# A change to a kernel

A Trainium2 kernel in raw Bass. Each change is traced through the code before it is run; then its result is given, and at the end why.

## The inputs

From the reference program:

~~~python
D_MODEL = 1024
BATCH = 1
SEQ = 1024
DEPTH = 2
GRID_W = 64
CTX_LEN = 256
HEAD_DIM = 64
N_FREQ = HEAD_DIM // 4
RET_HEADS = 4
SWA_Q_HEADS = 8
SWA_KV_HEADS = 2
GDN_HEADS = 4
RET_W = RET_HEADS * HEAD_DIM
SWA_W = SWA_Q_HEADS * HEAD_DIM
SWA_KV_W = SWA_KV_HEADS * HEAD_DIM
GDN_W = GDN_HEADS * HEAD_DIM
MIX_W = RET_W + SWA_W + GDN_W
IN_W = 4 * RET_W + SWA_W + 2 * SWA_KV_W + 4 * GDN_W + 4 * GDN_HEADS
WINDOW = 128
Q_BLOCK = 128
RET_CHUNK = 64
GDN_CHUNK = 64
CONV_W = 3
D_FF = ((8 * D_MODEL + 3 * 256 - 1) // (3 * 256)) * 256
ROPE_BASE = 10000.0
EPS = 1e-6
NEG_INF = -1e30
N_MOD = 6
kernel_name = 'hybrid_parallel_heads_dit_block'
_drawn_inputs = setup_inputs
def setup_inputs(seed: int = 0) -> dict:
    key = jax.random.key(seed)
    ks = jax.random.split(key, 20)
    def nrm(k, shape, scale):
        return jax.random.normal(k, shape, jnp.float32) * scale
    dt = jnp.exp(jax.random.uniform(ks[15], (DEPTH, 2, GDN_HEADS), jnp.float32,
                                    minval=np.log(1e-3), maxval=np.log(1e-1)))
    return {
        'x': nrm(ks[0], (BATCH, SEQ, D_MODEL), 1.0),
        'c': nrm(ks[1], (BATCH, D_MODEL), 1.0),
        'ctx': nrm(ks[2], (BATCH, CTX_LEN, D_MODEL), 1.0),
        'c_ctx': nrm(ks[3], (D_MODEL,), 1.0),
        'ada_w': nrm(ks[4], (DEPTH, D_MODEL, N_MOD * D_MODEL), 0.5 * D_MODEL ** -0.5),
        'ada_b': nrm(ks[5], (DEPTH, N_MOD * D_MODEL), 0.02),
        'norm_mix_w': 1.0 + nrm(ks[6], (DEPTH, D_MODEL), 0.02),
        'norm_ffn_w': 1.0 + nrm(ks[7], (DEPTH, D_MODEL), 0.02),
        'w_in': nrm(ks[8], (DEPTH, D_MODEL, IN_W), D_MODEL ** -0.5),
        'ret_rate': 5.0 + jnp.arange(RET_HEADS, dtype=jnp.float32) + nrm(ks[9], (DEPTH, 2, RET_HEADS), 0.1),
        'ret_norm_w': 1.0 + nrm(ks[10], (DEPTH, RET_W), 0.02),
        'swa_sinks': nrm(ks[11], (DEPTH, SWA_Q_HEADS), 1.0),
        'gdn_conv_w': nrm(ks[12], (DEPTH, CONV_W, 3 * GDN_W), CONV_W ** -0.5),
        'gdn_a_log': jnp.log(jax.random.uniform(ks[13], (DEPTH, 2, GDN_HEADS), jnp.float32,
                                                minval=1.0, maxval=16.0)),
        'gdn_dt_bias': dt + jnp.log(-jnp.expm1(-dt)),
        'gdn_norm_w': 1.0 + nrm(ks[14], (DEPTH, HEAD_DIM), 0.02),
        'w_out': nrm(ks[16], (DEPTH, MIX_W, D_MODEL), MIX_W ** -0.5),
        'w_ffn_in': nrm(ks[17], (DEPTH, D_MODEL, 2 * D_FF), D_MODEL ** -0.5),
        'w_ffn_out': nrm(ks[18], (DEPTH, D_FF, D_MODEL), D_FF ** -0.5),
        'final_norm_w': 1.0 + nrm(ks[19], (D_MODEL,), 0.02),
    }
def setup_inputs(seed=0):
    import zlib
    import numpy as np
    out = dict(_drawn_inputs(seed))
    spreads = {}
    factors = {'norm_mix_w': 7.427,
     'norm_ffn_w': 6.519,
     'ret_norm_w': 8.0,
     'swa_sinks': 8.0,
     'gdn_norm_w': 8.0,
     'final_norm_w': 2.833}
    for name, (base, spread) in spreads.items():
        noise = np.random.default_rng([zlib.crc32(name.encode()), seed]).standard_normal(out[name].shape)
        drawn = base * np.exp(spread * noise) if base else spread * noise
        out[name] = __import__('jax').numpy.asarray(drawn.astype(out[name].dtype))
    for name, factor in factors.items():
        out[name] = (out[name] * factor).astype(out[name].dtype)
    return out
~~~

## The kernel

This version passes the check below. Parts that the changes do not touch are left out, as marked.

~~~python
from contextlib import ExitStack
import numpy as np
import concourse.bass as bass
from concourse import mybir
ALU = mybir.AluOpType
ACT = mybir.ActivationFunctionType
AX = mybir.AxisListType
F32 = mybir.dt.float32
F32R = mybir.dt.float32r
P = 128
DM = 1024
KC = DM // P
CTX, LAT = 256, 1024
TOK = CTX + LAT
TILES = TOK // P
DEPTH = 2
HD = 64
RH, SH, GH = 4, 8, 4
IN_W = 2832
GROUPS, GW = 6, IN_W // 6
DFF = 2816
FC = DFF // P
NMOD = 6
EPS = 1e-6
# ... lines 25 to 33 stand in the diff
    return R0 + 1 + t * P + (t >= 2)
def token_slices(lo):
    full = [(0, 256), (256, 512), (768, 512)]
    return full if lo == 0 else full[1:]
class Stage:
# ... lines 39 to 43 left out
    def sb(self, name, shape, dt=F32):
        return self.mem.enter_context(self.nc.sbuf_tensor(f"{self.name}_{name}", shape, dt))
    def ps(self, name, shape, dt=F32):
        return self.mem.enter_context(self.nc.psum_tensor(f"{self.name}_{name}", shape, dt))
# ... lines 48 to 56 left out
def beside_scan(layer):
    return [(layer, 2, 3)] if layer + 1 < DEPTH else [(layer, 2, 2)]
def beside_gate(layer):
    return [(layer, 5, 1), (layer + 1, 0, 2)] if layer + 1 < DEPTH else [(layer, 4, 2)]
class Modulation:
    def __init__(self, nc, st, alloc, parts, cs, ada_w, ada_b, norms, ident, mods, first=None):
        self.parts, self.cs, self.ada_w, self.ada_b, self.norms, self.ident, self.mods = parts, cs, ada_w, ada_b, norms, ident, mods
# ... lines 64 to 82 left out
        for layer, first, n in self.parts:
# ... lines 84 to 88 left out
        at = 0
        for i, (layer, first, n) in enumerate(self.parts):
# ... lines 91 to 95 left out
        layer, col = self.half_of(i)
# ... lines 97 to 135 left out
    def gpsimd_begin(self, pool):
        pool.tensor_copy(self.pick, self.ident[:, 0:2]).then_inc(self.picked, 1)
        for quarter in range(1, 4):
            pool.wait_ge(self.picked, quarter)
            pool.tensor_tensor(self.pick, self.pick, self.ident[:, 32 * quarter:32 * quarter + 2], ALU.add).then_inc(self.picked, 1)
    def gpsimd_end(self, pool):
        pool.wait_ge(self.small_in, self.smalls)
        pool.wait_ge(self.cols_out, 1)
        at = 0
        for i, (layer, first, n) in enumerate(self.parts):
# ... lines 146 to 148 left out
            pool.tensor_tensor(mod[:, first * KC:(first + n) * KC, :], self.product[:, here, :],
                               self.bias[:, here].unsqueeze(2).broadcast_to([P, n * KC, 2]), ALU.add).then_inc(self.mod_done, 1)
        pool.wait_ge(self.mod_done, len(self.parts))
        for j, (i, turn) in enumerate(self.scales):
            mod, amix, affn = self.mods[self.parts[i][0]]
            out = amix if turn == 1 else affn
            pool.tensor_scalar(out[:], mod[:, turn * KC:(turn + 1) * KC, :], 1.0, None, ALU.add).then_inc(self.plus_one, 1)
# ... lines 156 to 158 left out
def modulation(nc, parts, cs, ada_w, ada_b, norms, ident, mods, x, x_in, x_landed):
    with Stage(nc, "ada") as st:
        m = Modulation(nc, st, lambda name, shape: st.sb(name, [P] + shape)[:], parts, cs, ada_w, ada_b, norms, ident, mods)
# ... lines 162 to 189 left out
def normed(nc, st, x, scale, mod, shift0, lo, hi_t, lo_t, ones, eps, bufs=None, ms=None, x_landed=None):
# ... lines 191 to 198 left out
    def act_norm(act, between=None):
# ... lines 200 to 210 left out
        def round_(s, k):
            t0, n = slices[s]
            v = 1 if t0 < CTX else 0
# ... lines 214 to 233 left out
    def dve_norm(dve):
        def scale_one(i):
            s, k = i // KC, i % KC
            t0, n = slices[s]
            v = 1 if t0 < CTX else 0
# ... lines 239 to 246 left out
        def rest(i):
            s, k = i // KC, i % KC
            t0, n = slices[s]
            v = 1 if t0 < CTX else 0
            dve.wait_ge(rounded, i + 1)
            dve.scalar_tensor_tensor(lo_t[:, k, t0:t0 + n], scaled[i % 2][:, 0:n], mod[:, shift0 + k, v:v + 1],
                                     hi_t[:, k, t0:t0 + n].bitcast(F32), ALU.add, ALU.subtract).then_inc(h_ready, 1)
# ... lines 254 to 264 left out
def normed_from(nc, st, x, total, scale, mod, shift0, lo, hi_t, lo_t, ones, eps, ident, scaled, spread, sums):
# ... lines 266 to 279 left out
    def act_norm(act, first=None, second=None):
# ... lines 281 to 285 left out
        for s, (t0, n) in enumerate(slices):
            v = 1 if t0 < CTX else 0
# ... lines 288 to 293 left out
    def dve_norm(dve, first=None, second=None):
# ... lines 295 to 297 left out
        for s, (t0, n) in enumerate(slices):
            g, each = tiles(s), [P, n // P, P]
            dve.scalar_tensor_tensor(total[:, t0:t0 + n].rearrange("p (g n) -> p g n", n=P), ident.unsqueeze(1).broadcast_to(each), float(DM),
# ... lines 301 to 303 left out
        def scale_one(i):
            s, k = i // KC, i % KC
            t0, n = slices[s]
            v = 1 if t0 < CTX else 0
# ... lines 308 to 315 left out
        for i in range(parts):
            s, k = i // KC, i % KC
            t0, n = slices[s]
            v = 1 if t0 < CTX else 0
# ... lines 320 to 322 left out
            dve.scalar_tensor_tensor(lo_t[:, k, t0:t0 + n], scaled[i % 2][:, 0:n], mod[:, shift0 + k, v:v + 1],
                                     hi_t[:, k, t0:t0 + n].bitcast(F32), ALU.add, ALU.subtract).then_inc(h_ready, 1)
# ... lines 325 to 327 left out
class Squares:
# ... lines 329 to 339 left out
    def gather(self, dve, m, s):
        t0, n = self.slices[s]
        i = m * len(self.slices) + s
        j = i - len(self.slices)
        if m:
            dve.wait_ge(self.squared, i + 1)
# ... lines 346 to 352 stand in the diff
        w_hi = st.sb("w_hi", [P, KC, 512], F32R)[:, :, 0:GW]
        w_lo = st.sb("w_lo", [P, KC, 512], F32R)[:, :, 0:GW]
        raw = st.sb("raw", [P, KC, GW])
        out = st.sb("out", [P, NO, GW])
        acc = [st.ps(f"acc{b}", [P, 512]) for b in range(NA)]
        b_s, b_D, b_g, b_h, b_k = [st.ps(f"b_{n}", [P, 512]) for n in "sDghk"]
        side = st.sb("side", [P, 3840 - TOK])
        kept = st.sb("kept", [P, TOK]) if total is None else total
        room = x[:].rearrange("p k n -> p (k n)")
        taken = {"x": 0, "side": 0, "kept": 0}
        def carve(where, shape):
            n = int(np.prod(shape))
            at = taken[where]
            taken[where] = at + n
            flat = {"x": room, "side": side[:], "kept": kept[:]}[where][:, at:at + n]
            if len(shape) == 1:
                return flat
            names = "abc"[:len(shape)]
            return flat.rearrange(f"p ({' '.join(names)}) -> p {' '.join(names)}", **dict(zip(names[:-1], shape[:-1])))
        slices = token_slices(0)
        scaled_n = [carve("side", [512]) for _ in range(2)]
        if total is None:
            sq_n = [carve("side", [512]) for _ in range(2)]
# ... lines 376 to 379 left out
        taken["side"] = taken["kept"] = 0
        pr, before, after = [[carve("x", [768]) for _ in range(2)] for _ in range(3)]
# ... lines 382 to 384 left out
        qg = carve("side", [2, 4, 64])
        khT, qhT = carve("side", [2, P]), carve("side", [2, P])
        nk, lt = carve("kept", [512]), carve("kept", [8, 64])
        gv = carve("kept", [256])
        kt2, at2 = carve("side", [2, 256]), carve("side", [2, 256])
        gqd = carve("side", [2, 2, P])
# ... lines 391 to 401 left out
        psum_done, copied_a, copied_d, stored = st.sem("psum_done"), st.sem("copied_a"), st.sem("copied_d"), [st.sem(f"stored{b}") for b in range(NO)]
# ... lines 403 to 407 left out
        mat = lambda m: mats[:, m, :]
        B4 = [P, 2, 4, 64]
        heads = lambda ap, n: ap.rearrange("p (h e) -> p h e", h=n)
# ... lines 411 to 418 stand in the diff
        def by_scalar(q):
            return q >= SOLVE - 1 or q % 2 == 0
        count_a = [sum(by_scalar(i) for i in range(q)) for q in range(SLOTS + 1)]
        count_d = [q - count_a[q] for q in range(SLOTS + 1)]
# ... lines 423 to 429 left out
        NB = 2 * TILES * GH
# ... lines 431 to 433 left out
        prod = [xs(4), side[0:NB, 0:2048].rearrange("p (s c j) -> p s c j", s=2, c=32)]
# ... lines 435 to 437 left out
        def substitute(eng, d, step):
# ... lines 439 to 444 left out
            row = xt[d][:, :, cols, r].unsqueeze(3).broadcast_to([NB, 2, n_c, n_a])
            n_col = n_in[d][:, :, r, behind].unsqueeze(2).broadcast_to([NB, 2, n_c, n_a])
            share = prod[d][:, :, 0:n_c, 0:n_a]
            eng.tensor_tensor(share, row, n_col, ALU.mult).then_inc(multiplied, 1)
            eng.wait_ge(multiplied, step + 1)
            eng.tensor_tensor(xt[d][:, :, cols, behind], xt[d][:, :, cols, behind], share, ALU.subtract).then_inc(summed, 1)
        with nc.Block() as block:
            @block.sync
            def _(sp):
# ... lines 454 to 456 left out
                def weights(g):
                    for k in range(KC):
                        if g:
                            sp.wait_ge(w_split, g * KC)
                        sp.dma_start(raw[:, k, :], w_in[layer, k * P:(k + 1) * P, g * GW:(g + 1) * GW]).then_inc(w_landed[k], 16)
                def rows_stored(q):
                    wait(stored[q % NO], stores_of(q % NO, q))
                def loads(j):
                    u, row = j % 2, row_of(j)
# ... lines 466 to 469 left out
                        for q in (s["ca"], s["cb"]):
                            wait(q, j - 1)
                    sp.dma_start(pr[u], proj[row:row + P, G_Q:G_Q + 768]).then_inc(in_main[u], 16)
# ... lines 473 to 479 stand in the diff
                def keep(phase, j):
                    to = pack[j]
# ... lines 482 to 502 left out
                weights(0)
                if x_copy is not None:
# ... lines 505 to 512 stand in the diff
                            rows_stored(i)
                        for t0, t1 in ((0, 2), (2, TILES)):
                            sp.dma_start(ab[:, t0:t1, :], proj[row_of(t0):row_of(t0) + (t1 - t0) * P, G_A:G_A + 16].rearrange("(t p) n -> p t n", p=P)).then_inc(s["in_gates"], 16)
                    if q == base(0) - 3:
# ... lines 517 to 520 left out
                    for j in range(TILES):
                        if q == base(j) - 3:
# ... lines 523 to 525 left out
                    if q == SOLVE:
# ... lines 527 to 540 left out
                for b in range(NO):
                    sp.wait_ge(stored[b], stores_of(b, SLOTS - 1))
# ... lines 543 to 546 left out
            def _(act):
                def split_hi(g):
                    for k in range(KC):
                        act.wait_ge(w_landed[k], g * 16 + 16)
# ... lines 551 to 557 stand in the diff
                    if q >= NO:
                        act.wait_ge(stored[q % NO], stores_of(q % NO, q - NO))
                    act.activation(out[:, q % NO, :], acc[q % NA][:, 0:GW], ACT.Copy).then_inc(copied_a, 1)
# ... lines 561 to 570 left out
                def part(phase, j):
# ... lines 572 to 579 left out
                    if phase == 0:
                        got("cb"); spent("sq", "kh", "qh", "gv")
                        act.activation(cv, pr[u], ACT.Silu).then_inc(s["cv"], 1)
# ... lines 583 to 597 left out
                    if phase == 4:
                        got("turned_d")
                        if j:
                            act.wait_ge(s["o_feat"], j * 16)
# ... lines 602 to 608 stand in the diff
                        part(phase, j)
                    if t == TILES - 1 and g + 1 < GROUPS:
                        split_hi(g + 1)
# ... lines 612 to 614 left out
            def _(pool):
# ... lines 616 to 645 left out
                for q in range(SLOTS):
                    for j in range(TILES):
                        if q == base(j) - 1:
# ... lines 649 to 661 left out
            def _(dve):
# ... lines 663 to 666 left out
                def copy(q):
                    dve.wait_ge(psum_done, q + 1)
                    if q >= NO:
                        dve.wait_ge(stored[q % NO], stores_of(q % NO, q - NO))
                    dve.tensor_copy(out[:, q % NO, :], acc[q % NA][:, 0:GW]).then_inc(copied_d, 1)
                over_tiles = lambda ap8: ap8.unsqueeze(1).broadcast_to([P, TILES, 8])
                def gates():
                    dve.wait_ge(s["in_gates"], 32)
                    dve.wait_ge(s["set_in"], 16)
                    dve.tensor_tensor(xa[:], ab[:, :, 0:8], over_tiles(dtb), ALU.add).then_inc(s["xa"], 1)
# ... lines 677 to 682 left out
                    dve.tensor_scalar(b1[:], be[:], 1.0, None, ALU.add).then_inc(s["b1"], 1)
# ... lines 684 to 686 left out
                    dve.scalar_tensor_tensor(xl[:], xa[:], 0.0, xl[:], ALU.max, ALU.add).then_inc(s["sp"], 1)
# ... lines 688 to 692 left out
                def part(phase, j):
# ... lines 694 to 701 left out
                    if phase == 0:
# ... lines 703 to 707 left out
                        dve.tensor_tensor(pr[u], pr[u], cw[:, 1, :], ALU.mult).then_inc(s["c1"], 1)
                        got("c1", "c0")
                        dve.tensor_tensor(pr[u], pr[u], before[u], ALU.add).then_inc(s["ca"], 1)
                        got("ca", "c2")
                        dve.tensor_tensor(pr[u], pr[u], after[u], ALU.add).then_inc(s["cb"], 1)
                    if phase == 1:
                        got("sq"); spent("rt")
                        dve.tensor_reduce(ss[:], heads(sq, 8), AX.X, ALU.add).then_inc(s["ss"], 1)
# ... lines 716 to 725 left out
                        dve.tensor_tensor(heads(kh, 4), heads(cv[:, 256:512], 4), rn[:, 4:8].unsqueeze(2).broadcast_to([P, 4, 64]), ALU.mult).then_inc(s["kh"], 1)
                        spent("qg")
                        dve.scalar_tensor_tensor(heads(qh, 4), heads(cv[:, 0:256], 4), 0.125, rn[:, 0:4].unsqueeze(2).broadcast_to([P, 4, 64]),
# ... lines 729 to 735 left out
                    if phase == 4:
# ... lines 737 to 741 left out
                        for to, name, o in ((lt.rearrange("p (d h) n -> p d h n", d=2), "lt", 0), (four(at2), "at", 128)):
                            for d in range(2):
                                for odd, bank in ((0, b_h), (1, b_k)):
                                    src = bank[:, 256 * odd + o:256 * odd + o + 128].rearrange("p (h n) -> p h n", h=2)
                                    last = dve.tensor_tensor(to[:, d, odd::2, :], src, de[:, d, odd::2, :], ALU.mult)
# ... lines 747 to 753 stand in the diff
                        part(phase, j)
                    if t == TILES - 1 and g + 1 < GROUPS:
                        split_lo(g + 1)
                    if not by_scalar(q):
                        copy(q)
                begin_solve(dve, 0)
                LATE = 12
                for step in range(31):
                    if step == LATE:
                        split_lo(GROUPS - 1)
                    substitute(dve, 0, step)
# ... lines 765 to 777 stand in the diff
                        for a, b, i in ((h_hi, w_hi, 0), (h_lo, w_hi, 1), (h_hi, w_lo, 2)):
                            mm = pe.matmul(acc[q % NA][:, 0:GW], a[:, k, tok], b[:, k, :], start=(k == 0 and i == 0), stop=(k == KC - 1 and i == 2))
                        if t == TILES - 1 and k < KC - 1:
                            mm.then_inc(w_used, 1)
                    mm.then_inc(psum_done, 1)
                def part(phase, j):
# ... lines 784 to 806 left out
                    if phase == 3:
# ... lines 808 to 812 left out
                        for odd, bank, name in ((0, b_h, "prod_e"), (1, b_k, "prod_o")):
# ... lines 814 to 825 left out
                for q in range(SLOTS):
# ... lines 827 to 862 left out
def ffn(nc, layer, x, lo, units, mod, affn, ones, eps, ident, total):
# ... lines 864 to 869 left out
    with Stage(nc, f"ffn{layer}") as st:
# ... lines 871 to 879 left out
        act_norm, pe_norm, dve_norm, h_ready = normed_from(nc, st, x, total, affn, mod, 3 * KC, lo, h_hi, h_lo, ones, eps, ident, halves,
# ... lines 881 to 954 left out
        def dve_down(dve, n, b, m0, each, last):
            behind = None
            for u in range(2):
                for e in range(each):
                    i, use = e % 2, b + u * (each // 2) + e // 2
                    m = m0 + (u * each + e)
                    for s, (t0, ln) in enumerate(slices):
                        v = 1 if t0 < CTX else 0
                        dve.wait_ge(full[i][s], use + 1)
                        xs = x[:, bass.ds(m, 1), t0:t0 + ln].rearrange("p a n -> p (a n)")
                        dve.scalar_tensor_tensor(xs, bank[i][s][:, 0:ln], mod[:, bass.ds(m + 5 * KC, 1), v], xs,
                                                 ALU.mult, ALU.add).then_inc(free[i][s], 1)
# ... lines 967 to 1033 left out
def constants():
# ... lines 1035 to 1048 left out
    for axis, at in enumerate((pos // 64, pos % 64)):
        ang = (at.astype(np.float32)[:, None] * freqs).reshape(8, P, 16)
        c, s = np.cos(ang), np.sin(ang)
# ... lines 1052 to 1058 left out
def meet(nc, layer, proj, rope, small, mats, ksteps, qsteps, pack, inv, feat, tot, us, swq, swk, t0, k_raw, q_first, early):
    with Stage(nc, f"met{layer}") as st:
        dual = lambda n, shape: [st.sb(f"{n}{u}", shape) for u in range(2)]
# ... lines 1062 to 1064 left out
        NR = 3
        OFFS = [(0, 0, 1), (0, 2, 3), (1, 1, 0), (1, 3, 2)]
        quarter = lambda b: slice(32 * b, 32 * b + 32)
        inner = lambda b: slice(32 * (b % 2), 32 * (b % 2) + 32)
        chunks = [slice(HD * c, HD * c + HD) for c in range(2)]
# ... lines 1070 to 1076 stand in the diff
        sm, lg, kd, qd = st.sb("sm", [P, 3, 8]), st.sb("lg", [P, 8]), st.sb("kd", [P, 2, RH]), st.sb("qd", [P, 2, 2, P])
        one = st.sb("one", [P, 1])
        gt, cd = st.sb("gt", [P, TILES, 2, 2, 2, 2]), st.sb("cd", [P, 2, 2, 2])
        far, keep, eg = st.sb("far", [P, 2, P]), st.sb("keep", [P, 2, P]), st.sb("eg", [P, 2, 4, P])
        b_r, b_q, b_k = [st.ps(f"b_{n}", [P, 512]) for n in "rqk"]
# ... lines 1082 to 1085 left out
        s = signals(st, """set_in const lnready lgn expo decays keys_in in0 in1 in2 rot swapped rotated rv rk turned_r turned_q turned_k
            ftr ftf ftb sqT skT o_pack0 o_pack1 o_feat0 o_feat1 passed handed totals_in fars egs cds kept masked cdhs gths""")
        dist, side_of = mats[:, C_DIST, :], lambda a: slice(64 * a, 64 * a + 64)
        ins = [s[f"in{u}"] for u in range(NR)]
        o_pack, o_feat = ([s[f"{n}{u}"] for u in range(2)] for n in ("o_pack", "o_feat"))
# ... lines 1091 to 1097 stand in the diff
                def wait(q, v):
                    sp.wait_ge(q, v)
                    sp.sem_inc(s["passed"], 1)
# ... lines 1101 to 1108 left out
                def turn_loads(t):
                    u, row = t % NR, row_of(t)
                    if t >= NR:
# ... lines 1112 to 1118 stand in the diff
                    for q in ("rk", "rv"):
                        wait(s[q], t + 1)
# ... lines 1121 to 1133 left out
                for t in range(TILES):
                    if t + NR < TILES:
                        turn_loads(t + NR)
# ... lines 1137 to 1152 left out
            def _(pe):
# ... lines 1154 to 1160 left out
                def turn_first(t):
                    got(t, "rotated"); spent(t, "ftf", "ftb", "ftr")
                    for c in range(4):
                        mm = pe.transpose(b_r[:, c * P:(c + 1) * P], hot[:, c * P:(c + 1) * P], ident)
                    mm.then_inc(s["turned_r"], 1)
                def turn_second(t):
                    spent(t, "sqT")
                    for c in range(4):
# ... lines 1169 to 1175 stand in the diff
                    u = t % 2
                    pe.wait_ge(landed[u], (t // 2 + 1) * NL)
                    pe.wait_ge(t_done, t + 1)
# ... lines 1179 to 1215 left out
            def _(act):
# ... lines 1217 to 1224 left out
                def plain(t):
                    u, r = t % 2, t % NR
                    act.wait_ge(ins[r], (t // NR + 1) * 32)
                    if t >= 2:
                        act.wait_ge(o_pack[u], (t // 2) * 16)
                    act.activation(pk[u][:, T_RV:T_RV + 256], pr[r][:, V_R:V_R + 256], ACT.Copy).then_inc(s["rv"], 1)
# ... lines 1231 to 1236 left out
                def second(t):
                    act.wait_ge(s["turned_q"], t + 1)
                    act.activation(swq[:, t].rearrange("p a n -> p (a n)"), b_q[:], ACT.Copy, scale=0.125).then_inc(s["sqT"], 1)
                    act.wait_ge(s["turned_k"], t + 1)
                    act.activation(swk[:, t * P:(t + 1) * P], b_k[:, 0:P], ACT.Copy).then_inc(s["skT"], 1)
# ... lines 1242 to 1266 left out
            def _(dve):
# ... lines 1268 to 1274 left out
                dve.tensor_tensor(kd[:], heads(lg[:], 2), ksteps[:].unsqueeze(2).broadcast_to([P, 2, RH]), ALU.mult).then_inc(s["expo"], 1)
# ... lines 1276 to 1280 left out
                def rotate(t):
                    u, r = t % 2, t % NR
                    dve.wait_ge(ins[r], (t // NR + 1) * 32)
                    if t:
                        for x in ("turned_r", "turned_q", "turned_k", "rk"):
# ... lines 1286 to 1292 stand in the diff
                        dve.tensor_tensor(eg[:], eg[:], keep[:].unsqueeze(2).broadcast_to([P, 2, 4, P]), ALU.mult).then_inc(s["kept"], 1)
                        dve.wait_ge(s["kept"], 1)
                        dve.tensor_tensor(early.mask, eg[:, 0], eg[:, 1], ALU.add).then_inc(s["masked"], 1)
                        dve.wait_ge(s["cds"], 1)
                        for p in range(2):
# ... lines 1298 to 1306 stand in the diff
                    dve.wait_ge(s["rotated"], t + 1)
                    if t == 0:
                        dve.wait_ge(s["decays"], 2)
# ... lines 1310 to 1312 left out
                    dve.tensor_tensor(to, heads(hot[:, 256:512], 4).unsqueeze(1).broadcast_to(B4), kd[:].unsqueeze(3).broadcast_to(B4), ALU.mult).then_inc(s["rk"], 1)
# ... lines 1314 to 1350 left out
            def _(pool):
                pool.memset(one[:], 1.0).then_inc(s["const"], 1)
                def swap(t):
                    u, r = t % 2, t % NR
# ... lines 1355 to 1361 stand in the diff
                            for axis in range(2):
                                sn = rp[r][:, 1, 32 * axis + 16 * half:32 * axis + 16 * half + 16].unsqueeze(1).broadcast_to([P, hs, 16])
                                pool.tensor_tensor(dst[:, :, axis, half, :], src[:, :, axis, 1 - half, :], sn, ALU.mult).then_inc(s["swapped"], 1)
# ... lines 1365 to 1378 left out
class EarlyTile:
    def __init__(self, nc, mem, layer, room, pack, feat, us, ada_w):
        sb = lambda name, shape: mem.enter_context(nc.sbuf_tensor(f"early{layer}_{name}", [P] + shape, F32, side="right"))[:]
        at = room.shape[1] - 3584
        cut = lambda lo, n: room[:, at + lo:at + lo + n]
# ... lines 1384 to 1409 left out
def scan(nc, layer, pack, feat, us, o_ret, o_gdn, beside, early):
    with Stage(nc, f"scn{layer}") as st:
# ... lines 1412 to 1421 left out
        b_z, b_o, b_S, b_k, b_r, b_R = [st.ps(f"b_{n}", [P, 512]) for n in ("z", "o", "S", "k", "r", "R")]
# ... lines 1423 to 1436 left out
        with nc.Block() as block:
# ... lines 1438 to 1525 left out
            def _(dve):
# ... lines 1527 to 1531 left out
                def body(n, u, t, tb):
                    v = t % NG
                    for c in range(2):
# ... lines 1535 to 1538 left out
                        dve.tensor_tensor(z[:], b_z[:, 0:256], u_i[c][v][:], ALU.add).then_inc(s["z_done"], 1)
                        if c == 0:
                            dve.wait_ge(s["k_sum"], t + 1)
                            dve.wait_ge(s["r_sum"], t)
                            dve.tensor_tensor(scores[:], b_k[:].rearrange("p (h n) -> p h n", h=4), mask[:], ALU.mult).then_inc(s["scored"], 1)
                        dve.wait_ge(s["dS_sum"], t * 2 + c + 1)
                        dve.wait_ge(s["Sg_done"], t * 4 + 2 * c + 2)
                        for p in range(2):
                            at = lambda b: b[:].rearrange("p (d a n) -> p d a n", d=2, a=2)[half(p), :, :, half(p)]
                            dve.tensor_tensor(S[half(p), :, :, half(p)], Sg[half(p), :, :, half(p)], at(b_S), ALU.add).then_inc(s["S_done"], 1)
                        if c == 1:
                            dve.wait_ge(s["dR_sum"], t + 1)
                            dve.wait_ge(s["Rg_done"], t + 1)
                            for p in range(2):
                                at = lambda b: b[:].rearrange("p (d a n) -> p d a n", d=2, a=2)[half(p), :, :, half(p)]
                                dve.tensor_tensor(R[half(p), :, :, half(p)], Rg[half(p), :, :, half(p)], at(b_R), ALU.add).then_inc(s["R_done"], 1)
                tiles(dve, body)
            @block.tensor
            def _(pe):
                pe.wait_ge(s["zeroed"], ZEROED)
                def body(n, u, t, tb):
# ... lines 1560 to 1562 left out
                    for c in range(2):
# ... lines 1564 to 1576 left out
                        if c == 0:
# ... lines 1578 to 1580 left out
                            for a in range(2):
                                mm = pe.matmul(b_k[:, 256 * a:256 * a + 256], rk[u][:, a, :], rqz[u][:, a].rearrange("p q n -> p (q n)"), start=True, stop=True)
# ... lines 1583 to 1622 left out
def window(nc, layer, t0, proj, swq, sinks, mats, ys_hi, ys_lo, k_raw, q_first, early):
    NT = TILES - t0
    G = NT * SH
    with Stage(nc, f"win{layer}") as st:
# ... lines 1627 to 1630 left out
        ident, edge = st.sb("ident", [P, P], F32R), st.sb("edge", [P, 2, P], F32R)
# ... lines 1632 to 1654 left out
        with nc.Block() as block:
            @block.sync
            def _(sp):
# ... lines 1658 to 1662 left out
                sp.dma_start(values[:, 0:2, :], proj[R0 + 1:R0 + 1 + CTX, S_V:S_V + P].rearrange("(b p) n -> p b n", p=P)).then_inc(s["set_in"], 16)
                sp.dma_start(values[:, 2:TILES, :], proj[row_of(2):row_of(2) + LAT, S_V:S_V + P].rearrange("(b p) n -> p b n", p=P)).then_inc(s["set_in"], 16)
# ... lines 1665 to 1703 left out
            def _(pe):
                def scores(g):
# ... lines 1706 to 1717 left out
                    if n:
# ... lines 1719 to 1721 left out
                        if len(local) == 3:
                            both = out[:, 128:512].rearrange("p (b n) -> p b n", b=3)[:, 0::2, :]
                            pe.matmul(both, ident[:], edge[:], start=False, stop=True)
                        elif local[0] == T + t0:
                            pe.matmul(out[:, 384:512], ident[:], edge[:, 1, :], start=False, stop=True)
                        else:
                            pe.matmul(out[:, 256:384], ident[:], edge[:, 0, :], start=False, stop=True)
                    pe.matmul(out[:, 512:512 + CTX], q, k_hi[u][:, 0:CTX], start=True, stop=False)
                    pe.matmul(out[:, 512:512 + CTX], q, k_lo[u][:, 0:CTX], start=False, stop=True).then_inc(s["s_sum"], 1)
# ... lines 1731 to 1778 left out
            def _(dve):
# ... lines 1780 to 1787 left out
                def maximum(g):
# ... lines 1789 to 1795 left out
                    dve.tensor_reduce(top[i][:, h:h + 1], b_s[g % 2][:, 512 - n:512 + CTX], AX.X, ALU.max, negate=True).then_inc(s["topped"], 1)
# ... lines 1797 to 1804 left out
                def shift(T):
# ... lines 1806 to 1809 left out
                    dve.tensor_tensor(shifted[i][:], sink[:], nmax[i][:], ALU.add).then_inc(s["shifts"], 1)
                def invert(T):
# ... lines 1812 to 1816 left out
                    dve.tensor_tensor(den[i][:], part[i][:], esink[i][:], ALU.add).then_inc(s["dens"], 1)
# ... lines 1818 to 1842 left out
            def _(act):
                for u in range(2):
                    act.activation(k_hi[u][:], k_raw[u][:], ACT.Copy).then_inc(s["k_rounded"], 1)
                    if u == 0:
                        act.activation(ident[:], mats[:, C_ID, :], ACT.Copy).then_inc(s["ready"], 1)
                def exponentials(g):
# ... lines 1849 to 1856 left out
                    act.activation(prob[g % 2][:, 0:n + CTX], b_s[g % 2][:, 512 - n:512 + CTX], ACT.Exp, bias=nmax[i][:, h:h + 1],
# ... lines 1858 to 1893 left out
def gated(nc, layer, t0, proj, norm_w, mats, o_ret, o_gdn, yr_hi, yr_lo, eps, beside):
# ... lines 1895 to 1897 left out
    NU = len(UNITS)
    chunk = (0, 2)
    with Stage(nc, f"gate{layer}") as st:
# ... lines 1901 to 1908 left out
        ins = [st.sem(f"in{k}") for k in range(NU)]
# ... lines 1910 to 1914 left out
        with nc.Block() as block:
            @block.sync
            def _(sp):
                for k, (g, i) in enumerate(UNITS):
                    row = row_of(t0 + 2 * g)
                    sp.dma_start(gin[:, k], proj[row:row + W, (R_G, G_Z)[i]:(R_G, G_Z)[i] + 256].rearrange("(b p) n -> p b n", p=P)).then_inc(ins[k], 16)
# ... lines 1921 to 1927 left out
            def _(pool):
                m.gpsimd_begin(pool)
                for k, (g, i) in enumerate(UNITS):
                    o = (o_ret, o_gdn)[i]
                    pool.tensor_tensor(o[:, 0, :, tokens(g)], o[:, 0, :, tokens(g)], o[:, 1, :, tokens(g)], ALU.add).then_inc(s["added"], 1)
                m.gpsimd_end(pool)
            @block.tensor
            def _(pe):
                def turn(k):
                    pe.wait_ge(ins[k], 16)
# ... lines 1938 to 2049 left out
def mixed(nc, layer, lo, x, x_copy, units, mod, ys, yr, total):
# ... lines 2051 to 2053 left out
    with Stage(nc, f"mix{layer}") as st:
# ... lines 2055 to 2061 left out
        with nc.Block() as block:
# ... lines 2063 to 2096 left out
            def _(dve):
                def add(m):
                    n, u = divmod(m, 2)
                    dve.wait_ge(x_in[m], 16)
                    for s, (t0, ln) in enumerate(slices):
                        v = 1 if t0 < CTX else 0
                        dve.wait_ge(full[u][s], n + 1)
                        dve.scalar_tensor_tensor(x[:, m, t0:t0 + ln], bank[u][s][:, 0:ln], mod[:, 2 * KC + m, v:v + 1], x[:, m, t0:t0 + ln],
                                                 ALU.mult, ALU.add).then_inc(free[u][s], 1)
# ... lines 2106 to 2108 left out
                for m in range(KC):
                    add(m)
                    if m + 2 < KC:
                        w.rest(dve, m % 2, m // 2 + 1)
def final(nc, x, norm_w, out, ones, eps, ident, total):
    slices = token_slices(CTX)
    with Stage(nc, "fin") as st:
# ... lines 2116 to 2121 left out
        whole = slice(CTX // P, TILES)
        tiles = lambda i: slice(slices[i][0] // P, (slices[i][0] + slices[i][1]) // P)
        with nc.Block() as block:
# ... lines 2125 to 2147 left out
            def _(dve):
# ... lines 2149 to 2151 left out
                for i, (t0, n) in enumerate(slices):
                    g, each = tiles(i), [P, n // P, P]
                    dve.scalar_tensor_tensor(total[:, t0:t0 + n].rearrange("p (g n) -> p g n", n=P), ident.unsqueeze(1).broadcast_to(each), float(DM),
# ... lines 2155 to 2161 left out
def begin(nc, loads, zeros, fills):
    with Stage(nc, "begin") as st:
        zero = st.sb("zero", [P, 768])
        loaded, zeroed, filled, stored = (st.sem(n) for n in ("loaded", "zeroed", "filled", "stored"))
        with nc.Block() as block:
            @block.sync
            def _(sp):
# ... lines 2169 to 2171 left out
                for dst in zeros:
                    sp.dma_start(dst, zero[0:dst.shape[0], 0:dst.shape[1]]).then_inc(stored, 16)
# ... lines 2174 to 2181 left out
def program(nc, x_in, cs, ada_w, ada_b, norm_mix, norm_ffn, w_in, small, sinks, conv_w, mix_norm, w_out, w_ffn,
            final_norm, mats_in, tri_in, ksteps_in, qsteps_in, rope, out):
    scratch = lambda name, shape: nc.dram_tensor(name, shape, F32, kind="Internal").ap()
    proj = scratch("proj", (ROWS, IN_W))
# ... lines 2186 to 2192 left out
    with ExitStack() as mem:
        def sb(name, shape):
            return mem.enter_context(nc.sbuf_tensor(name, shape, F32))
# ... lines 2196 to 2198 left out
        mods = [(sb(f"mod{l}", [P, NMOD * KC, 2]), sb(f"amix{l}", [P, KC, 2]), sb(f"affn{l}", [P, KC, 2])) for l in range(DEPTH)]
        pads = [(P, P + 1), (R0 + 1 + CTX, R0 + 2 + CTX), (ROWS - P - 1, ROWS - P)]
# ... lines 2201 to 2204 left out
        begin(nc, [(mats[:], mats_in), (tri[:], tri_in), (ksteps[:], ksteps_in), (qsteps[:], qsteps_in)],
              [proj[a:b, G_Q:G_Q + 768] for a, b in pads],
              [(ones[:], 1.0 / DM), (eps[:], EPS)])
        total, held = None, ExitStack()
        for layer in range(DEPTH):
            lo = 0 if layer < DEPTH - 1 else CTX
# ... lines 2211 to 2214 left out
            front(nc, layer, x, None if layer else x_landed, x_mid if layer else None, w_in, proj, mod, amix, ones, eps, conv_w, small, mats, tri, pack, feat, diag, inv, tot, total)
            held.close()
            def beside(st, parts, apart=(), first=None):
                taken = [0]
                def alloc(name, shape):
                    if name in apart:
                        return st.sb(name, [P] + shape)[:]
                    at = taken[0]
                    taken[0] = at + int(np.prod(shape))
                    flat = room[:, at:taken[0]]
                    if len(shape) == 1:
                        return flat
                    return flat.rearrange("p (a b) -> p a b", a=shape[0])
# ... lines 2228 to 2230 left out
            with Stage(nc, f"o{layer}") as so:
                ys = [so.sb(f"ys_{n}", [P, 4, TOK], F32R) for n in ("hi", "lo")]
                with ExitStack() as first:
                    k_raw, q_first = [[first.enter_context(nc.sbuf_tensor(f"{n}{layer}{u}", [P, size], F32)) for u in range(2)] for n, size in (("k_raw", TOK), ("q_first", 4 * P))]
                    q_first = [q[:].rearrange("p (c n) -> p c n", c=4) for q in q_first]
                    meet(nc, layer, proj, rope, small, mats, ksteps, qsteps, pack, inv, feat, tot, us, swq, swk, t0, k_raw, q_first, early)
                    window(nc, layer, t0, proj, swq, sinks, mats, *ys, k_raw, q_first, early)
# ... lines 2238 to 2241 left out
                gated(nc, layer, t0, proj, mix_norm, mats, o_ret, o_gdn, *yr, eps, lambda st: beside(st, beside_gate(layer)))
                total = held.enter_context(nc.sbuf_tensor(f"total{layer}", [P, TOK], F32, side="right"))[:]
# ... lines 2244 to 2298 left out
~~~

## The check

Each version is built for the chip and then run in the instruction-level simulator with its race detector on. The run must end, and the outputs must be finite and agree with the reference within bounds. A version can fail by a data race, a semaphore race, a deadlock, NaN or inf, wrong values, a read of memory that it has not written, or a refusal by the build. The simulator fills memory that was never written with NaN and refuses most reads of bytes that still belong to an earlier tile.

## Change 1, to the kernel above

~~~diff
--- before.py
+++ after.py
@@ -25,9 +25,9 @@
 NEG = -1e30
 G_A, G_B, G_Q, G_K, G_V = 0, 8, 16, 272, 528
 R_Q, R_K, R_V = 784, 1040, 1296
-S_Q, S_K, S_V = 1552, 2064, 2192
+S_V, S_K, S_Q = 1552, 1680, 1808
 R_G, G_Z = 2320, 2576
-COLUMNS = ((2816, 16), (1792, 768), (0, 768), (1024, 768), (768, 256), (2560, 256))
+COLUMNS = ((2816, 16), (1792, 768), (0, 768), (1664, 128), (1536, 128), (1024, 512), (768, 256), (2560, 256))
 R0 = P
 ROWS = R0 + TOK + 3 + P
 def row_of(t):
@@ -346,7 +346,9 @@
             dve.tensor_tensor(self.total[:, t0:t0 + n], self.total[:, t0:t0 + n], self.scratch[j % 2][:, 0:n], ALU.add).then_inc(self.gathered, 1)
 def front(nc, layer, x, x_landed, x_copy, w_in, proj, mod, amix, ones, eps, conv_w, small, mats, tri, pack, feat, diag, inv, tot, total):
     with Stage(nc, f"frt{layer}") as st:
-        SLOTS = GROUPS * TILES
+        WORK = [(g, t) for g in range(GROUPS) for t in range(TILES) if layer + 1 < DEPTH or t * P >= CTX or g * GW < S_Q]
+        SLOTS = len(WORK)
+        first_of = [min(q for q in range(SLOTS) if WORK[q][0] == g) for g in range(GROUPS)]
         NA, NO = 3, 5
         h_hi = st.sb("h_hi", [P, KC, TOK], F32R)
         h_lo = st.sb("h_lo", [P, KC, TOK], F32R)
@@ -411,8 +413,9 @@
         per_head = lambda ap8: heads(ap8, 2).unsqueeze(3).broadcast_to(B4)
         over_dirs = lambda ap256: heads(ap256, 4).unsqueeze(1).broadcast_to(B4)
         four = lambda ap: ap.rearrange("p a (h n) -> p a h n", h=4)
+        STEP = 12 if layer + 1 < DEPTH else 10
         def base(j):
-            return 15 + (12 * j) // 5
+            return 15 + (STEP * j) // 5
         def phases(q):
             return [(q - base(j), j) for j in range(TILES) if 0 <= q - base(j) <= 5]
         SOLVE = base(TILES - 1) + 6
@@ -473,7 +476,7 @@
                     sp.dma_start(before[u], proj[row - 1:row - 1 + P, G_Q:G_Q + 768]).then_inc(in_side[u], 16)
                     sp.dma_start(after[u], proj[row + 1:row + 1 + P, G_Q:G_Q + 768]).then_inc(in_side[u], 16)
                 def store(q):
-                    g, t = divmod(q, TILES)
+                    g, t = WORK[q]
                     wait_copied(sp, q)
                     row = row_of(t)
                     sp.dma_start(proj[row:row + P, g * GW:(g + 1) * GW], out[:, q % NO, :]).then_inc(stored[q % NO], 16)
@@ -505,8 +508,8 @@
                     sp.dma_start(x_copy, x[:]).then_inc(s["x_kept"], 16)
                 sp.dma_start(sm[:], small[layer]).then_inc(s["set_in"], 16)
                 for q in range(SLOTS):
-                    g, t = divmod(q, TILES)
-                    if t == 1 and g + 1 < GROUPS:
+                    g, t = WORK[q]
+                    if q == first_of[g] + 1 and g + 1 < GROUPS:
                         weights(g + 1)
                     if q == TILES + 1:
                         for i in range(TILES - NO, TILES):
@@ -551,7 +554,7 @@
                         if k < KC - 1:
                             act.wait_ge(w_used, (g - 1) * (KC - 1) + k + 1)
                         else:
-                            act.wait_ge(psum_done, g * TILES)
+                            act.wait_ge(psum_done, first_of[g])
                         act.activation(w_hi[:, k, :], raw[:, k, :], ACT.Copy).then_inc(w_rounded, 1)
                 def copy(q):
                     act.wait_ge(psum_done, q + 1)
@@ -602,7 +605,7 @@
                         act.activation(gqd, b_g[:].rearrange("p (d a n) -> p d a n", d=2, a=2), ACT.Copy).then_inc(s["ftd"], 1)
                 act_norm(act)
                 for q in range(SLOTS):
-                    g, t = divmod(q, TILES)
+                    g, t = WORK[q]
                     if q == base(0) - 2:
                         gates()
                     for phase, j in phases(q):
@@ -747,7 +750,7 @@
                             last.then_inc(s[name], 1)
                 dve_norm(dve)
                 for q in range(SOLVE):
-                    g, t = divmod(q, TILES)
+                    g, t = WORK[q]
                     if q == base(0) - 2:
                         gates()
                     for phase, j in phases(q):
@@ -765,13 +768,13 @@
             @block.tensor
             def _(pe):
                 def project(q):
-                    g, t = divmod(q, TILES)
+                    g, t = WORK[q]
                     tok = slice(t * P, (t + 1) * P)
                     at = sum(t * P >= t0 + n for t0, n in slices)
                     if q >= NA:
                         wait_copied(pe, q - NA)
                     for k in range(KC):
-                        if t == 0:
+                        if q == first_of[g]:
                             pe.wait_ge(w_split, g * KC + k + 1)
                         if g == 0:
                             pe.wait_ge(h_ready, at * KC + k + 1)
@@ -1070,7 +1073,7 @@
         w_o, u_o = st.sb("w_o", [P, 2, 2, 2, HD]), st.sb("u_o", [P, 512])
         b_w = [st.ps(f"b_w{c}", [P, 512]) for c in range(2)]
         b_y, b_g, b_u = [st.ps(f"b_{n}", [P, 512]) for n in "ygu"]
-        pr, rp = [[st.sb(f"{n}{u}", shape) for u in range(NR)] for n, shape in (("pr", [P, 1408]), ("rp", [P, 2, 64]))]
+        pr, rp = [[st.sb(f"{n}{u}", shape) for u in range(NR)] for n, shape in (("pr", [P, 1536]), ("rp", [P, 2, 64]))]
         hot, swp = st.sb("hot", [P, 1152]), dual("swp", [P, 1152])
         hp = st.sb("hp", [P, 512])
         pk, ft = dual("pk", [P, 768]), dual("ft", [P, 8, P])
@@ -1091,7 +1094,7 @@
         B4 = [P, 2, 4, 64]
         heads = lambda ap, n: ap.rearrange("p (h e) -> p h e", h=n)
         ident = mats[:, C_ID, :]
-        Q_R, V_R, Q_S = R_Q - R_Q, R_V - R_Q, S_Q - R_Q
+        Q_R, V_R, K_S = R_Q - R_Q, R_V - R_Q, S_K - R_Q
         with nc.Block() as block:
             @block.sync
             def _(sp):
@@ -1112,7 +1115,7 @@
                         wait(s["swapped"], (t - NR + 1) * 8)
                         for q in ("rot", "rv"):
                             wait(s[q], t - NR + 1)
-                    sp.dma_start(pr[u][:], proj[row:row + P, R_Q:R_Q + 1408]).then_inc(ins[u], 16)
+                    sp.dma_start(pr[u][:], proj[row:row + P, R_Q:R_Q + 1536]).then_inc(ins[u], 16)
                     sp.dma_start(rp[u][:], rope[t]).then_inc(ins[u], 16)
                 def stores(t):
                     u = t % 2
@@ -1169,7 +1172,7 @@
                         mm = pe.transpose(b_q[:, c * P:(c + 1) * P], hp[:, c * P:(c + 1) * P], ident)
                     mm.then_inc(s["turned_q"], 1)
                     spent(t, "skT")
-                    pe.transpose(b_k[:, 0:P], hot[:, 1024:1152], ident).then_inc(s["turned_k"], 1)
+                    pe.transpose(b_k[:, 0:P], hot[:, 512:640], ident).then_inc(s["turned_k"], 1)
                 turn_first(0)
                 turn_second(0)
                 for t in range(TILES):
@@ -1286,7 +1289,7 @@
                             dve.wait_ge(s[x], t)
                     cos = lambda n: rp[r][:, 0, :].unsqueeze(1).broadcast_to([P, n, 64])
                     dve.tensor_tensor(heads(hot[:, 0:512], 8), heads(pr[r][:, Q_R:Q_R + 512], 8), cos(8), ALU.mult)
-                    dve.tensor_tensor(heads(hot[:, 512:1152], 10), heads(pr[r][:, Q_S:Q_S + 640], 10), cos(10), ALU.mult).then_inc(s["rot"], 1)
+                    dve.tensor_tensor(heads(hot[:, 512:1152], 10), heads(pr[r][:, K_S:K_S + 640], 10), cos(10), ALU.mult).then_inc(s["rot"], 1)
                     if t == 0:
                         dve.wait_ge(s["egs"], 8)
                         dve.wait_ge(s["fars"], 4)
@@ -1298,9 +1301,8 @@
                             dve.tensor_copy(early.cdh[side_of(p)], cd[side_of(p), :, :, p]).then_inc(s["cdhs"], 1)
                     dve.wait_ge(s["rot"], t + 1)
                     dve.wait_ge(s["swapped"], t * 8 + 8)
-                    dve.tensor_tensor(hot[:, 0:512], hot[:, 0:512], swp[u][:, 0:512], ALU.add)
-                    dve.tensor_tensor(hot[:, 1024:1152], hot[:, 1024:1152], swp[u][:, 1024:1152], ALU.add)
-                    side = lambda ap: ap[:, 512:1024].rearrange("p (u c n) -> p u c n", u=2, c=4)
+                    dve.tensor_tensor(hot[:, 0:640], hot[:, 0:640], swp[u][:, 0:640], ALU.add)
+                    side = lambda ap: ap[:, 640:1152].rearrange("p (u c n) -> p u c n", u=2, c=4)
                     dve.tensor_tensor(hp[:].rearrange("p (c u n) -> p u c n", c=4, u=2), side(hot), side(swp[u]), ALU.add).then_inc(s["rotated"], 1)
                 def decay_keys(t):
                     u = t % 2
@@ -1355,7 +1357,7 @@
                     pool.wait_ge(ins[r], (t // NR + 1) * 32)
                     if t >= 2:
                         pool.wait_ge(s["rotated"], t - 1)
-                    for base, hs, at in ((Q_R, 8, 0), (Q_S, 10, 512)):
+                    for base, hs, at in ((Q_R, 8, 0), (K_S, 10, 512)):
                         src = pr[r][:, base:base + hs * 64].rearrange("p (h a u f) -> p h a u f", h=hs, a=2, u=2)
                         dst = swp[u][:, at:at + hs * 64].rearrange("p (h a u f) -> p h a u f", h=hs, a=2, u=2)
                         for half in range(2):
~~~

### Trace

1. The hunks in order.
 - Constants: `S_V, S_K, S_Q = 1552, 1680, 1808`, and `COLUMNS` reordered to match.
 - `front`: `WORK`, `SLOTS = len(WORK)` and `first_of` replace the fixed 60 slots.
 - `STEP` is 12 or 10 and feeds `base(j)`, hence `SOLVE`, `phases` and `by_scalar`.
 - `store`: g, t from `WORK` (DRAM rows of `proj`, `out`, `stored`).
 - sync loop: `weights(g + 1)` at `first_of[g] + 1` (`raw`, `w_landed`).
 - `split_hi`: the wait on `psum_done` becomes `first_of[g]` (`w_hi`).
 - ACT loop and DVE loop: g, t from `WORK`.
 - PE `project`: g, t from `WORK`; the `w_split` wait at `first_of[g]`.
 - `meet`: `pr` becomes 1536 wide, `K_S` replaces `Q_S`, the load is 1536 wide, the transpose into `b_k` reads `hot[:, 512:640]`, and DVE and pool ranges shift.

2. Do the columns still agree with their names? Widths accumulate as 16, 784, 1552, 1680, 1808, 2320, 2576, 2832. Source 1664 is V, landing at 1552 = `S_V`. Source 1536 is K, landing at 1680 = `S_K`. Source 1024 is Q, landing at 1808 = `S_Q`, and the gates follow at 2320 and 2576. The order is consistent.

3. `WORK` by hand. GW = 472, so groups start at 0, 472, 944, 1416, 1888, 2360. In layer 0 every pair is kept: SLOTS = 60. In layer 1 the pairs (4,0), (4,1), (5,0), (5,1) fall out, since 1888 and 2360 are not below 1808 and tiles 0 and 1 lie below CTX. SLOTS = 56 and `first_of` = 0, 10, 20, 30, 40, 48. Group 3 still occupies slots 30 to 39, with (3, 9) at slot 39.

4. Does `meet` in layer 1 read unwritten DRAM for the two skipped tiles? It reads `proj[row:row + P, R_Q:R_Q + 1536]`, columns 784 to 2319, of which 1888 to 2319 were not written in layer 1 for tiles 0 and 1. `proj` is one scratch made once in `program`, and layer 0 stored every pair into it, so those bytes hold finite layer-0 values. They reach the context rows of `swq`. `window` takes `NT = TILES - t0`; the line setting t0 is left out. K and V lie at 1552 to 1807, inside group 3, which is kept for all tiles.

5. Rotation in `meet`. K_S = 1680 - 784 = 896, and 896 + 640 = 1536, the new width of `pr`. `hot[:, 512:1152]` then holds K in 512:640 and Q in 640:1152. `hot[:, 0:640]` is summed with `swp`, covering both retention operands and K. `side` takes 640:1152 as 2 x 4 x 64, which fills `hp`. The transpose takes `hot[:, 512:640]`, which is K. On pool the bases are (Q_R, 8, 0) and (K_S, 10, 512); two bases, two halves and two axes keep eight `swapped` increments per tile. One uncounted add is gone, and `rotated` still rises once per tile, on the last add. VectorE is a strict FIFO. The growth of `pr` is 3 x 128 x 4 = 1536 bytes per partition, and the total cannot be formed from the printed lines.

6. The schedule by hand. Layer 0: base = 15, 17, 19, 22, 24, 27, 29, 31, 34, 36; SOLVE = 36 + 6 = 42. Layer 1: base(j) = 15 + 2j, so base(9) = 33 and SOLVE = 33 + 6 = 39. Does the constant gap of two break the phase order? At one slot an earlier tile is at phase 4 while the next is at 2 and the next at 0, listed oldest first. Layer 0 already has this pattern at slot 19 (tiles 0, 1, 2). Tile j at phase p finds tile j - 1 at phase p + 2 earlier in the same list, so the order stays linear. The bodies of `got` and `spent` are left out.

7. Does `split_hi` in layer 1 wait for the right projection count? For g = 4 it waits for `psum_done` of 40, and for g = 5 of 48, which are the slots preceding each group. `w_used` is incremented at t = 9, k < 7, once per group and k, so `(g - 1) * (KC - 1) + k + 1` still counts correctly. The ACT loop runs `for q in range(SLOTS)`, so it meets slots 39 and 47, where t = 9, and calls `split_hi(4)` and `split_hi(5)`.

8. Does the DVE loop meet the same slots? It runs `for q in range(SOLVE)`, with `if t == TILES - 1 and g + 1 < GROUPS: split_lo(g + 1)`.
 - Layer 0: q runs 0 to 41. The slots with t = 9 are 9, 19, 29, 39, giving `split_lo` of 1, 2, 3, 4. Group 5 is handled afterwards by `if step == LATE: split_lo(GROUPS - 1)`.
 - Layer 1: q runs 0 to 38. The slots with t = 9 are 9, 19, 29 only, giving `split_lo` of 1, 2, 3. Slot 39, which is (3, 9), lies just outside. After the loop come `begin_solve(dve, 0)` and 31 substitution steps, with `split_lo(5)` alone at step 12.
 So `split_lo(4)` is never called in the printed DVE program of layer 1. The body of `split_lo` is left out; by its name and the waits on `w_split` it provides KC increments per group.

9. Who waits for the missing increments? PE at slot 40 is `first_of[4]`, so `pe.wait_ge(w_split, g * KC + k + 1)` asks for 33 at k = 0. Groups 0 to 3 gave 32. On sync, `weights(5)` at q = 41 asks `sp.wait_ge(w_split, g * KC)` = 40 before loading `raw`.

10. Could `split_lo(5)` at step 12 supply the 33rd increment? If it waits for the hi half of group 5, that comes from `split_hi(5)`, which waits for `w_landed[k]` at 96. That DMA sits behind sync's wait for 40. The circle is PE on DVE, DVE on ACT, ACT on sync, sync on DVE. If `split_lo(5)` did not wait for that hi half, the total would still be 5 x 8 = 40, while PE at slot 48 asks for 41 to 48. The wait is unsatisfied either way, so the body's contents do not rescue it.

11. Remaining place: copy ownership. `by_scalar(q)` is true from SOLVE - 1 = 38 on, so ACT copies slots 38 to 55 and DVE copies odd slots up to 37, all below 39. `count_a` and `count_d` follow the new SLOTS. These agree with the shorter DVE loop; only the weight split does not.

12. Weighing. The column relabelling, the skipped slots and the `meet` ranges hold as far as printed. The fault is certain on every schedule: in layer 1 the shortened SOLVE of 39 drops the DVE slot that splits group 4's low weights, and PE can never receive the full `w_split`. Layer 0 runs through with SOLVE = 42. The forecast is a hang in the second layer's `front`, met before any output is compared.

Verdict before the run: it deadlocks (chance of passing: 3 in 100).

### Result

The version deadlocked.

~~~text
DeadlockException: Deadlock detected!
simulate(): machine quiescent with 52 timeline(s) still parked — deadlock:
  core 0 I-15285: parked on SemWait { wait: SyncWait { sync_type: semaphore, id: 123, ant_name: Some("frt1_copied_a"), wait_mode: sem_ge_imm, wait_value: Some(22), wait_reg: None }, receive_overhead_ns: 0 }
  core 0 I-15848: parked on SemWait { wait: SyncWait { sync_type: semaphore, id: 122, ant_name: Some("frt1_psum_done"), wait_mode: sem_ge_imm, wait_value: Some(41), wait_reg: None }, receive_overhead_ns: 4 }
  core 0 I-17020: parked on SemWait { wait: SyncWait { sync_type: semaphore, id: 119, ant_name: Some("frt1_w_rounded"), wait_mode: sem_ge_imm, wait_value: Some(41), wait_reg: None }, receive_overhead_ns: 7 }
[cut]
~~~

## Trying a fix

Step 8 found the fault: layer 1's DVE loop ends before slot 39 and omits `split_lo(4)`. The cut message fits: `psum_done` 41 is ACT's `copy(40)`, `copied_a` 22 is its count through slot 40, likely sync's `store(40)`, and `w_rounded` 41 is likely DVE in `split_lo(5)`.

~~~diff
--- before.py
+++ after.py
@@ -760,4 +760,7 @@
                     if not by_scalar(q):
                         copy(q)
+                for g in range(1, GROUPS - 1):
+                    if first_of[g] > SOLVE:
+                        split_lo(g)
                 begin_solve(dve, 0)
                 LATE = 12
~~~

The loop reaches slot `first_of[g] - 1` only when `first_of[g] <= SOLVE`, so the added test names exactly the missed group: 4 in layer 1 (40 against 39), none in layer 0. Group 5 keeps its late call, and `w_split` reaches 40, then 48. DVE now waits for `split_hi(4)`, which ACT reaches at slot 39 without the solve, as far as printed. No memory is added. Layer 1's later stages have not run yet, and a second fault there is the main risk. Chance of passing: 87 in 100.

The patched version passed the check.

The pass confirms that `split_lo(4)` was the missing call and that no second fault lay behind it in the check; it was not run on a chip. The patch cures the fault and keeps `STEP`, `WORK` and the relabelled columns. It puts one weight split before `begin_solve(dve, 0)` in layer 1 and adds nothing in layer 0. A `STEP` of 11 would give `SOLVE` 40 and take slot 39 into the loop, untried. That `split_hi(4)` does not need the solve was partly a guess at left-out lines.

## Why change 1 failed

The rule comes from the code: PE gets through a group's first slot only when `w_split` has reached KC increments for that group and for every earlier one, so DVE must call `split_lo` for every group from 1 on. Before the change both layers had `SOLVE` 42, so the loop took in slot 39. A chip would hang too: with `split_lo(4)` missing, only `split_lo(5)` could still raise `w_split`, and it likely waits on ACT, which waits on PE. Even without that wait the total would stop at 40, below the 41 that PE asks for at slot 48.

The trace in hindsight. The forecast was right, by the right cause. Steps 8 and 9 decided it: slot 39 outside a loop of 39 trips, 32 increments against a wait for 33.

Step 10 is false in "ACT on sync, sync on DVE". ACT is parked in `copy(40)` on PE and has not reached `split_hi(5)`; sync is likely parked in `store(40)` on ACT, before its `w_split` wait for 40. The true circle is PE on DVE, DVE on ACT, ACT on PE.

The message likely settles step 10's open branch: `split_lo(5)` waits for the hi half. Step 8 guessed KC increments per `split_lo`; step 4 left t0 open, and step 6 left `got` and `spent` open. The patched version keeps those lines and passes.

To carry over. When a change shortens a slot schedule that several engines walk with different loop bounds, list for each engine the slots at which its per-group work fires, and compare the total increments with the largest wait.
